# A change to a kernel

A Trainium2 kernel in raw Bass. Each change is traced through the code before it is run; then its result is given, and at the end why.

## The inputs

From the reference program:

~~~python
D_MODEL = 1024
BATCH = 1
SEQ = 512
DEPTH = 1
CHUNK = 64
N_MEM = 256
EPS = 1e-6
ROPE_THETA = 10000.0
NEG = -1e30
A_HEADS = 4
A_DK = 64
A_DV = 2 * A_DK
A_QK_W = A_HEADS * 2 * A_DK
A_WIDTH = A_HEADS * A_DV
Q_BLOCK = 128
B_HEADS = 8
B_DH = 64
B_WIDTH = B_HEADS * B_DH
B_LEFT_CHUNKS = 8
B_MAX_REL = 256
X_HEADS = 4
X_DH = D_MODEL // X_HEADS
D_FF = -(-(8 * D_MODEL) // (3 * 256)) * 256
OFF_QA = 0
OFF_KA = OFF_QA + A_QK_W
OFF_VA = OFF_KA + A_QK_W
OFF_QB = OFF_VA + A_WIDTH
OFF_KB = OFF_QB + B_WIDTH
OFF_VB = OFF_KB + B_WIDTH
OFF_GA = OFF_VB + B_WIDTH
OFF_GB = OFF_GA + D_MODEL
IN_COLS = OFF_GB + D_MODEL
GRID_W = 64
CTX_LEN = 256
D_HYENA = 512
D_GLA = D_MODEL - D_HYENA
GLA_HEADS = 4
GLA_DK = D_GLA // 2
GLA_DV = D_GLA
GLA_HEAD_DK = GLA_DK // GLA_HEADS
GLA_HEAD_DV = GLA_DV // GLA_HEADS
GATE_RANK = 16
GATE_NORMALIZER = 16.0
GLA_CHUNK = 64
SHORT_CONV = 3
FILTER_EMB = 33
FILTER_BANDS = (FILTER_EMB - 1) // 2
FILTER_HIDDEN = 64
FAST_DECAY_PCT = 0.3
def setup_inputs(seed=0):
    out = dict(first_inputs(seed))
    for name, value in second_inputs(seed + 1).items():
        if name != "x":
            out[name + "_2"] = value
    return out
def setup_inputs(seed=0):
    import zlib
    import numpy as np
    out = dict(_drawn_inputs(seed))
    spreads = {}
    factors = {'lam_k1': 3.595,
     'lam_q2': 3.807,
     'rel_bias': 8.0,
     'norm_cross_g': 8.0,
     'norm_mem_g': 6.595,
     'ctx_2': 3.68,
     'c_ctx_2': 4.791,
     'conv_b_2': 3.777,
     'gk_b_fwd_2': 8.0,
     'gk_w_bwd_2': 3.787,
     'gk_b_bwd_2': 8.0,
     'gla_norm_2': 8.0,
     'norm_ffn_g': 5.65,
     'norm_mlp_2': 3.799}
    for name, (base, spread) in spreads.items():
        noise = np.random.default_rng([zlib.crc32(name.encode()), seed]).standard_normal(out[name].shape)
        drawn = base * np.exp(spread * noise) if base else spread * noise
        out[name] = __import__('jax').numpy.asarray(drawn.astype(out[name].dtype))
    for name, factor in factors.items():
        out[name] = (out[name] * factor).astype(out[name].dtype)
    return out
~~~

## The kernel

This version passes the check below. Parts that the changes do not touch are left out, as marked.

~~~python
from contextlib import ExitStack
import concourse.bass as bass
import numpy as np
from concourse import mybir
ALU = mybir.AluOpType
ACT = mybir.ActivationFunctionType
AX = mybir.AxisListType
F32 = mybir.dt.float32
F32R = mybir.dt.float32r
P = 128
D = 1024
DT = D // P
S = 512
ST = S // P
# ... lines 15 to 18 left out
NCH = S // CHUNK
A_HEADS, A_DK = 4, 64
B_HEADS, B_DH = 8, 64
X_HEADS = 4
D_FF = 2816
FT = D_FF // P
# ... lines 25 to 29 left out
HT = D_HY // P
G_HEADS = 4
RANK = 16
# ... lines 33 to 40 left out
SLOTS = 3
SLAB_KT = 8
# ... lines 43 to 47 left out
VEC_AT, _at = {}, 0
for _name, _n in VEC_ROWS:
    VEC_AT[_name] = _at
# ... lines 51 to 53 left out
class Stage:
    def __init__(self, name, n, kt, source, unroll=3):
        self.name, self.n, self.kt, self.source, self.unroll, self.base = name, n, kt, source, unroll, 0
class Pos:
    def __init__(self, stage, it, j, lo):
        self.it, self.j, self.lo = it, j, lo
        self.pair = it * (stage.unroll // 2) + (lo + j) // 2
        self.i = it * stage.unroll + (lo + j)
        b = stage.base + lo + j
        self.slot = b % SLOTS
        self.turn = it * (stage.unroll // SLOTS) + b // SLOTS
        self.u = self.i + stage.base
def each_unit(eng, stage, body, lo=0, hi=None):
# ... lines 67 to 81 left out
class Own:
    def __init__(self, eng, sem):
        self.eng, self.sem, self.n, self.at = eng, sem, 0, 0
    def mark(self, ins):
        ins.then_inc(self.sem, 1)
        self.n += 1
    def settle(self):
        self.eng.wait_ge(self.sem, self.at + self.n)
    def step(self, ins):
        self.mark(ins)
        self.settle()
# ... lines 93 to 96 left out
def build(nc, t, out):
    ctx = ExitStack()
    with ctx:
        top = [16512]
        def place(name, shape, dt=F32, at=None):
            size = int(np.prod(shape[1:])) * 4
            if at is None:
                at = top[0]
                top[0] += (size + 31) // 32 * 32
            assert at + size <= 229344, (name, at + size)
            return nc.alloc_sbuf_tensor_at(name, shape, dt, offset=at)
        def sem(name):
            return ctx.enter_context(nc.semaphore(name))
        raw = [place(f"raw{i}", [P, SLAB_KT, P]) for i in range(SLOTS)]
        WH = [place(f"WH{i}", [P, SLAB_KT, P], F32R) for i in range(SLOTS)]
        WL = [place(f"WL{i}", [P, SLAB_KT, P], F32R) for i in range(SLOTS)]
        x = place("x", [P, DT, S])
        h_at = top[0]
        hH = place("hH", [P, DT, S], F32R)
        hL = place("hL", [P, DT, S], F32R)
        r = place("r", [P, S])
        acc = place("acc", [P, S])
        tmp = [place(f"tmp{i}", [P, S]) for i in range(4)]
        ident = place("ident", [P, P])
        ones = place("ones", [P, P])
        swap = place("swap", [P, P])
# ... lines 123 to 128 stand in the diff
        lam_s = place("lam_s", [P, 8])
        tiny = place("tiny", [P, 16])
        mask_row = place("mask_row", [1, P + CHUNK])
        nrm = place("nrm", [P, HT])
        gate_w = place("gate_w", [2 * RANK, 2, 256])
        Z = top[0]
        def z(name, kb, shape, dt=F32):
            return place(name, shape, dt, at=Z + int(kb * 1024))
# ... lines 137 to 141 left out
        kB = z("kB", 24, [P, 4, S])
        vA = z("vA", 32, [P, ST, S])
        vB = z("vB", 40, [P, ST, S])
        gates = z("gates", 48, [P, 2 * DT, S])
        tok = z("tok", 48, [P, ST, D])
# ... lines 147 to 153 stand in the diff
        pA = [hz(f"pA{i}", 16 + 4 * i, [P, 2, S]) for i in range(2)]
        pB = [hz(f"pB{i}", 16 + 2 * i, [P, S]) for i in range(4)]
        mgH = z("mgH", 0, [P, DT, S], F32R)
        mgL = z("mgL", 16, [P, DT, S], F32R)
        memtok = z("memtok", 32, [P, 2, D])
# ... lines 159 to 164 left out
        oH = z("oH", 0, [P, DT, S], F32R)
        oL = z("oL", 16, [P, DT, S], F32R)
# ... lines 167 to 219 left out
        YH = z("YH", 57, [P, 2 * HT, S], F32R)
        YL = z("YL", 40, [P, 2 * HT, S], F32R)
        yt = z("yt", 16, [P, HT, S])
        yH = z("yH", 0, [P, DT, S], F32R)
        yL = z("yL", 73, [P, DT, S], F32R)
        mH = [z(f"mH{i}", 32 * i, [P, DT, S], F32R) for i in range(2)]
        mL = [z(f"mL{i}", 32 * i + 16, [P, DT, S], F32R) for i in range(2)]
        final = z("final", 64, [P, ST, D])
# ... lines 228 to 233 stand in the diff
            return lambda pos: v[:, :, bass.ds(pos.i * P + c0 * P, P)]
# ... lines 235 to 240 stand in the diff
        up_b = t["w_up_b"][0].rearrange("(k p) n -> p k n", p=P)
        w_in2 = t["w_in_2"][0]
        w_m1, w_m2 = t["w_mlp1_2"][0], t["w_mlp2_2"][0]
        gates_slab = w_in2.rearrange("(k p) n -> p k n", p=P)[:, :, N_IN_2 - 2 * RANK:N_IN_2]
        stages = [
            Stage("rope", 8, DT, columns(w_in)),
            Stage("va", 4, DT, columns(w_in, c0=8)),
# ... lines 248 to 253 stand in the diff
            Stage("mv", 8, DT, columns(w_ckv, c0=8)),
            Stage("cq", 8, DT, columns(t["w_cq"][0])),
            Stage("co", 8, DT, columns(t["w_co"][0])),
            Stage("gu", 44, DT, pairs(gu[:, :, 0:D_FF], gu[:, :, D_FF:2 * D_FF]), 6),
            Stage("dn0", 8, 8, columns(t["w_down"][0], 0, 8)),
            Stage("dn1", 8, 7, columns(t["w_down"][0], 8, 7)),
            Stage("dn2", 8, 7, columns(t["w_down"][0], 15, 7)),
# ... lines 261 to 280 left out
        for s_ in stages:
            s_.base = total
            total += s_.n
        st = {s_.name: s_ for s_ in stages}
        all_units = [(s_, i) for s_ in stages for i in range(s_.n)]
        width = lambda s_: 2 * RANK if s_.name == "grp" else P
        slab_in = [sem(f"slab_in{i}") for i in range(SLOTS)]
        high_done = sem("high_done")
        low_done = sem("low_done")
        unit_done = sem("unit_done")
        bank_free = sem("bank_free")
        res = {n: sem("res_" + n) for n in
               ("rope", "up", "out", "co", "gu", "dn2", "wo", "m1", "m2_3")}
        tok_in, const_in, vec_in, lam_in, rope_in, rel_in = (
            sem(n) for n in ("tok_in", "const_in", "vec_in", "lam_in", "rope_in", "rel_in"))
        vec_t, vec_ok, x_t, x_sq, x_c, x_acc, stat_sum, stat_v, stat_r = (
            sem(n) for n in ("vec_t", "vec_ok", "x_t", "x_sq", "x_c", "x_acc", "stat_sum",
                             "stat_v", "stat_r"))
        silu_c, rel_ok, rel_out, rel_back, rel_mm, bias_ok = (
# ... lines 300 to 307 stand in the diff
        head_sq, head_mm, head_v, head_r = (sem(n) for n in ("head_sq", "head_mm", "head_v", "head_r"))
        y_ok, silu_done, mem_in, own_v, own_a, mod_ok = (
            sem(n) for n in ("y_ok", "silu_done", "mem_in", "own_v", "own_a", "mod_ok"))
        ctx_in, gate_in, gla_in, filt_in = (sem(n) for n in ("ctx_in", "gate_in", "gla_in", "filt_in"))
        fx_ok, fx_sq, fx_acc, md_t, md_h, md_ok = (
            sem(n) for n in ("fx_ok", "fx_sq", "fx_acc", "md_t", "md_h", "md_ok"))
        g_mm, g_y, g_ln, g_cum, g_ex, g_arg, g_ex2, g_qk, g_done = (
            sem("gla_" + n) for n in ("mm", "y", "ln", "cum", "ex", "arg", "ex2", "qk", "done"))
        kend_mm, kend_kept, state_mm, state_ok, fb_mm, att_ok, o_mm, o_sq = (
            sem(n) for n in ("kend_mm", "kend_kept", "state_mm", "state_ok", "fb_mm", "att_ok", "o_mm", "o_sq"))
        gh_mm, gh_v, gh_r, gh_y = (sem("gla_head_" + n) for n in ("mm", "v", "r", "y"))
        f_mm, f_arg, f_sin, f_out = (sem("filt_" + n) for n in ("mm", "arg", "sin", "out"))
        ab_done, ab_sq, ab_h, ab_l, nrm_mm, nrm_v, nrm_r = (
            sem(n) for n in ("ab_done", "ab_sq", "ab_h", "ab_l", "nrm_mm", "nrm_v", "nrm_r"))
        w_ok, wt_mm, wt_h, wt_l, y_t, y_h, y_l, yt_mm, y2_ok = (
            sem(n) for n in ("w_ok", "wt_mm", "wt_h", "wt_l", "y_t", "y_h", "y_l", "yt_mm", "y2_ok"))
# ... lines 324 to 329 stand in the diff
                return vec[:, c + i:c + i + 1]
            return vec[:, c:c + 8][:, bass.ds(i, 1)]
        ATT = {"a": (A_HEADS * ST, 2, 3), "b": (B_HEADS * ST, 3, 4), "c": (X_HEADS * ST, 3, 4)}
        def keys_of(kind, qt):
            return 2 if kind == "c" else qt + 1
# ... lines 335 to 337 left out
        def _(sp):
            sp.dma_start(tok[:], t["x"][0].rearrange("(t p) d -> p t d", p=P)).then_inc(tok_in, 16)
            for k, dst in enumerate((ident, swap, anti)):
                sp.dma_start(dst[:], t["k_square"][k]).then_inc(const_in, 16)
            def stream(stage, lo=0, hi=None):
# ... lines 343 to 364 stand in the diff
            for name in ("out", "mk", "mv", "cq"):
                stream(st[name])
            sp.wait_ge(bank_free, st["cq"].base)
            sp.dma_start(ctxtok[:], t["ctx_2"][0].rearrange("(t p) d -> p t d", p=P)).then_inc(ctx_in, 16)
            for name in ("co", "gu", "dn0", "dn1", "dn2"):
                stream(st[name])
            stream(st["hyp"])
            sp.wait_ge(unit_done, st["hyp"].base)
            sp.dma_start(masks[:], t["k_square"][3:5].rearrange("k p c -> p k c")).then_inc(gla_in, 16)
            sp.dma_start(reset[:], t["k_reset"]).then_inc(gla_in, 16)
# ... lines 375 to 377 left out
            sp.wait_ge(g_done, 4)
            sp.dma_start(zT[:], t["k_z"]).then_inc(filt_in, 16)
            sp.dma_start(fw[0:EMB, 0, :], t["filt_w1_2"][0]).then_inc(filt_in, 16)
            sp.dma_start(fw[:, 1, :], t["filt_w2_2"][0]).then_inc(filt_in, 16)
            sp.dma_start(fw[:, 2, :], t["filt_w3_2"][0]).then_inc(filt_in, 16)
            sp.dma_start(fout[:], t["filt_wout_2"][0]).then_inc(filt_in, 16)
            for k, name in enumerate(("filt_b1_2", "filt_b2_2", "filt_b3_2", "filt_freq_2")):
                sp.dma_start(fvec[:, k:k + 1], t[name].rearrange("a p -> p a")).then_inc(filt_in, 16)
            sp.dma_start(decay[:], t["k_decay"].rearrange("(t p) c -> p t c", p=P)).then_inc(filt_in, 16)
# ... lines 387 to 389 left out
            for k in range(2):
                c = slice(k * D // 2, (k + 1) * D // 2)
                sp.wait_ge(fin_c, (k + 1) * DT // 2)
                sp.dma_start(out[0].rearrange("(t p) d -> p t d", p=P)[:, :, c], final[:, :, c]).then_inc(fin_out, 16)
            sp.wait_ge(fin_out, 32)
        @block.gpsimd
        def _(pool):
# ... lines 397 to 404 left out
            pool.dma_start(hankel[:], bass.AP(bias_dram, MAX_REL - P + 1, [[1, P], [768, B_HEADS], [1, S]])).then_inc(rel_back, 16)
            def low(stage):
                n = width(stage)
                def one(pos):
                    pool.wait_ge(high_done, pos.u + 1)
                    pool.tensor_tensor(WL[pos.slot][:, 0:stage.kt, 0:n], raw[pos.slot][:, 0:stage.kt, 0:n],
                                       WH[pos.slot][:, 0:stage.kt, 0:n].bitcast(F32),
                                       ALU.subtract).then_inc(low_done, 1)
# ... lines 413 to 416 left out
        def _(act):
# ... lines 418 to 449 left out
            def high_at(u, result=None):
                if u < len(all_units):
                    high(all_units[u][0], u % SLOTS, u // SLOTS, result, u - SLOTS + 1)
            def prep(tiles, n0, keep):
                n = tiles * P
                for k in range(DT):
                    act.wait_ge(x_t, n0 + k + 1)
                    if k >= 2:
                        act.wait_ge(x_acc, n0 + k - 1)
                    dst = keep[:, k, :] if keep is not None else tmp[k % 2][:, 0:n]
                    act.activation(dst, bank(3 + k % 2, n), ACT.Copy).then_inc(x_c, 1)
                    act.wait_ge(x_c, n0 + k + 1)
                    act.activation(tmp[2 + k % 2][:, 0:n], dst, ACT.Square).then_inc(x_sq, 1)
            def stat(name, dst, n=S):
                act.wait_ge(stat_v, stat_no[name] + 1)
                act.activation(dst[:, 0:n], tmp[3][:, 0:n], ACT.Sqrt).then_inc(stat_r, 1)
            def finish(stat_name):
                stat(stat_name, r)
                for k in range(DT):
                    act.wait_ge(fin_t, k + 1)
                    act.activation(final[:, :, k * P:(k + 1) * P],
                                   bank(3 + k % 2).rearrange("p (t c) -> p t c", c=P), ACT.Copy).then_inc(fin_c, 1)
# ... lines 472 to 475 left out
            act.activation(cS[:, :, 0], vec[:, VEC_AT["c_2"]:VEC_AT["c_2"] + DT], ACT.Silu).then_inc(silu_c, 1)
            act.activation(cS[:, :, 1], vec[:, VEC_AT["c_ctx_2"]:VEC_AT["c_ctx_2"] + DT], ACT.Silu).then_inc(silu_c, 1)
            act.wait_ge(lam_ok, 2)
            act.activation(lam_s[:, 2:4], lam_s[:, 0:2], ACT.Exp).then_inc(lam_exp, 1)
            stat("x", r)
            follow(st["rope"])
            def keep_v(dst, n0, which, tt=ST):
                def one(i):
                    act.wait_ge(v_turned, n0 + i + 1)
                    act.activation(dst[:, 0:tt, i * P:(i + 1) * P],
                                   bank(5 + (n0 + i) % 2, tt * P).rearrange("p (t c) -> p t c", c=P),
                                   ACT.Copy).then_inc(v_kept, 1)
                return one
            def values(stage, dst, n0, tt=ST):
                one = keep_v(dst, n0, stage, tt)
                for i in range(stage.n):
                    high_at(stage.base + i + SLOTS)
                    if i >= 1:
                        one(i - 1)
                one(stage.n - 1)
            values(st["va"], vA, 0)
            follow(st["qkb"])
            values(st["vb"], vB, 4)
# ... lines 499 to 504 stand in the diff
                for s_ in range(items + lag):
                    if s_ < items:
                        n, qt = s_, s_ % ST
                        nk = keys_of(kind, qt) * P
                        act.wait_ge(maxed[kind], n + 1)
                        for c in range(comps):
                            j = 2 * (n % 2) + c
                            if kind == "a":
                                src, dst = bank(3 + j, nk), pA[n % 2][:, c, 0:nk]
# ... lines 514 to 516 left out
                            elif kind == "b":
                                src, dst, scale = pB[n % 4][:, 0:nk], pB[n % 4][:, 0:nk], 1.0
                            else:
                                src, dst, scale = bank(3 + n % 4, nk), pC[n % 4][:, 0:nk], 1.0 / 16
# ... lines 521 to 527 left out
                    if m >= 0:
                        h, qt = m // ST, m % ST
                        kn = keys_of(kind, qt)
                        act.wait_ge(turned[kind], m + 1)
                        if h >= 2:
                            act.wait_ge(pv_done[kind], h - 1)
                        dst = (pcT if kind == "c" else attT)[h % 2]
# ... lines 535 to 542 stand in the diff
            act.wait_ge(y_ok, 2)
            prep(2, 8, None)
            stat("mem", rm, MEM)
            follow(st["up"])
            follow(st["out"])
# ... lines 548 to 556 left out
            def silu(pos):
                if (pos.lo + pos.j) % 2 == 0:
                    act.wait_ge(bank_free, pos.u + 1)
                    act.activation(tmp[pos.slot][:], tmp[pos.slot][:], ACT.Silu).then_inc(silu_done, 1)
# ... lines 561 to 570 left out
            def modulate(n0, n, shift, dh):
                for k in range(DT):
                    act.wait_ge(md_t, n0 + k + 1)
# ... lines 574 to 578 left out
            def keep_gla_v(i):
# ... lines 580 to 582 left out
                act.activation(vGc[:, :, c], bank(7, MEM).rearrange("p (t c) -> p t c", c=P), ACT.Copy).then_inc(v_kept, 1)
# ... lines 584 to 656 left out
            for tt in range(HT):
                act.wait_ge(wt_mm, tt + 1)
                act.activation(wtH[:, tt, :], bank(3 + tt), ACT.Copy).then_inc(wt_h, 1)
            for i in range(8):
                high_at(st["uu"].base + i + SLOTS)
                if i >= 4:
# ... lines 663 to 665 left out
                    act.activation(YH[:, HT + k, :], tmp[2 * (k % 2) + 1][:], ACT.Copy).then_inc(y_h, 1)
# ... lines 667 to 674 left out
        def _(pe):
# ... lines 676 to 679 left out
            pe.transpose(ps[:, 4, 0:n], vecload[0:n, 1, :], ident[0:n, 0:n]).then_inc(vec_t, 1)
            def prep(src, tiles, n0):
                for k in range(DT):
                    if n0 == 0 and k == 0:
                        pe.wait_ge(vec_ok, 1)
                    if k >= 2:
                        pe.wait_ge(x_c, n0 + k - 1)
# ... lines 687 to 689 left out
            def stat(name, ready, value, n=S):
                pe.wait_ge(ready, value)
                pe.matmul(bank(7, n), ones[:], acc[:, 0:n], start=True, stop=True).then_inc(stat_sum, 1)
            def unit(pos, stage, rh, rl, n=S, m=P, extra=None):
                pe.wait_ge(low_done, pos.u + 1)
                if not isinstance(pos.u, int) or pos.u >= SLOTS:
                    pe.wait_ge(bank_free, pos.u - (SLOTS - 1))
                for dst, rh_, rl_, n_ in [(bank(pos.slot, n, m), rh, rl, n)] + ([extra(pos)] if extra else []):
                    k = 0
                    for w, a in ((WH, rh_), (WH, rl_), (WL, rh_)):
                        for q in range(stage.kt):
                            ins = pe.matmul(dst, w[pos.slot][:, q, 0:m], a[:, q, :], start=(k == 0),
# ... lines 702 to 707 stand in the diff
            def finish(stat_name):
                for k in range(DT):
                    pe.wait_ge(fin_h, k + 1)
                    if k >= 2:
                        pe.wait_ge(fin_c, k - 1)
                    for i in range(ST):
                        ins = pe.transpose(ps[:, 3 + k % 2, i * P:(i + 1) * P], tmp[k % 2][:, i * P:(i + 1) * P], ident[:])
# ... lines 715 to 728 left out
            for i in range(stage.n + 1):
                if i < stage.n:
                    unit(Pos(stage, 0, i, 0), stage, hH, hL)
                if i >= 1:
                    pe.wait_ge(bank_free, stage.base + i)
# ... lines 734 to 736 left out
            def turn_v(n0, i, tt=ST, src=None):
                pe.wait_ge(bank_free, n0[0] + i + 1)
# ... lines 739 to 744 left out
            def values(name, rh, rl, c0, n=S):
                stage = st[name]
                for i in range(stage.n + 1):
                    if i < stage.n:
                        unit(Pos(stage, 0, i, 0), stage, rh, rl, n)
                    if i >= 1:
                        turn_v((stage.base, c0), i - 1, n // P)
            values("va", hH, hL, 0)
# ... lines 753 to 767 stand in the diff
                    if s_ < items:
                        n, h, qt = s_, s_ // ST, s_ % ST
                        nk = keys_of(kind, qt) * P
                        q = slice(qt * P, (qt + 1) * P)
                        if kind == "a":
                            if n >= 2:
                                pe.wait_ge(exped["a"], n - 1)
                            for c in range(2):
                                rows = slice(64 * c, 64 * c + 64)
                                dst = ps[:, 3 + 2 * (n % 2) + c, 0:nk]
# ... lines 778 to 780 left out
                        elif kind == "b":
                            if n >= 4:
                                pe.wait_ge(maxed["b"], n - 3)
                            rows = slice(64 * (h % 2), 64 * (h % 2) + 64)
                            ins = pe.matmul(bank(3 + n % 4, nk), qB[rows, h // 2, q], kB[rows, h // 2, 0:nk],
                                            start=True, stop=True)
                        else:
                            if n >= 4:
                                pe.wait_ge(exped["c"], n - 3)
                            for j in range(2):
                                ins = pe.matmul(bank(3 + n % 4, nk), qc[:, 2 * h + j, q], kc[:, 2 * h + j, :],
# ... lines 792 to 798 stand in the diff
                        if m >= 2:
                            pe.wait_ge(kept[kind], m - 1)
                        src = {"a": lambda c: pA[m % 2][:, 0, c], "b": lambda c: pB[m % 4][:, c],
                               "c": lambda c: pC[m % 4][:, c]}[kind]
                        for b in range(keys_of(kind, m % ST)):
                            ins = pe.transpose(ps[:, (7, 2)[m % 2], b * P:(b + 1) * P], src(slice(b * P, (b + 1) * P)), ident[:])
                        ins.then_inc(turned[kind], 1)
                    if m >= 1 and m % ST == 0:
                        h = m // ST - 1
                        pe.wait_ge(kept[kind], ST * (h + 1))
                        if kind == "c":
                            if h >= 1:
                                pe.wait_ge(pv_out["c"], 2 * h)
# ... lines 812 to 815 left out
                        else:
                            if kind == "a":
                                if h >= 1:
                                    pe.wait_ge(pv_out["a"], h)
                                v, c, rows = vA, slice(h * P, (h + 1) * P), slice(0, P)
                            else:
                                if h >= 2 and h % 2 == 0:
                                    pe.wait_ge(pv_out["b"], h // 2)
                                v, c, rows = vB, slice(h * B_DH, (h + 1) * B_DH), slice(64 * (h % 2), 64 * (h % 2) + 64)
                            for b in range(ST):
# ... lines 826 to 836 stand in the diff
            for h in range(A_HEADS):
                pe.wait_ge(head_sq, h + 1)
                pe.matmul(bank(3 + h), ones[:], tmp[h][:], start=True, stop=True).then_inc(head_mm, 1)
            pe.wait_ge(mem_in, 16)
            pe.wait_ge(head_v, A_HEADS)
            prep(memtok, 2, 8)
            stat("mem", x_acc, 2 * DT, MEM)
            pe.wait_ge(y_ok, 2)
# ... lines 845 to 852 stand in the diff
            values("mv", memH, memL, 8, MEM)
            units("cq", hH, hL)
            pe.wait_ge(bank_free, st["co"].base)
            pe.wait_ge(v_kept, 16)
            attend("c")
# ... lines 858 to 877 stand in the diff
                stage = st[name]
                return lambda pos: unit(pos, stage, hH, hL, S, width(stage),
                                        lambda pos: (bank(3 + pos.slot, MEM, width(stage)), cH, cL, MEM))
            each_unit(pe, st["kp"], with_context("kp"))
            stage = st["vp"]
            one = with_context("vp")
            for i in range(stage.n + 1):
                if i < stage.n:
                    one(Pos(stage, 0, i, 0))
                if i >= 1:
                    c = i - 1
                    pe.wait_ge(bank_free, stage.base + c + 1)
# ... lines 890 to 897 left out
            pe.wait_ge(bank_free, st["sa"].base)
# ... lines 899 to 916 left out
            for g in range(4):
# ... lines 918 to 920 left out
                for half in range(2):
                    h = 2 * (g % 2) + half
                    rows = slice(64 * half, 64 * half + 64)
# ... lines 924 to 935 left out
            for s_ in range(G_HEADS + 2):
                if s_ < G_HEADS:
                    h = s_
                    rows = slice(64 * (h % 2), 64 * (h % 2) + 64)
# ... lines 940 to 949 left out
                if 0 <= h < G_HEADS:
                    rows = slice(64 * (h % 2), 64 * (h % 2) + 64)
# ... lines 952 to 993 left out
            units("sa", abH[:, 0], abL[:, 0])
            units("sb", abH[:, 1], abL[:, 1])
            pe.wait_ge(w_ok, HT)
            for tt in range(HT):
                for i in range(HT):
                    ins = pe.transpose(ps[:, 3 + tt, i * P:(i + 1) * P], wk[:, i, tt * P:(tt + 1) * P], ident[:])
# ... lines 1000 to 1023 stand in the diff
        def _(dve):
            own = Own(dve, own_v)
            def taken(u):
                dve.wait_ge(bank_free, u + 1)
            def stat(name, n=S):
                dve.wait_ge(stat_sum, stat_no[name] + 1)
                own.step(dve.tensor_scalar(tmp[3][:, 0:n], bank(7, n), 1.0 / D, EPS, ALU.mult, ALU.add))
# ... lines 1031 to 1034 left out
            def prep(tiles, n0, kept_, g, dh, dl):
                n = tiles * P
                own.step(dve.memset(acc[:], 0.0))
                for k in range(DT):
                    dve.wait_ge(x_sq, n0 + k + 1)
# ... lines 1040 to 1043 left out
                    dve.tensor_tensor(acc[:, 0:n], acc[:, 0:n], tmp[2 + k % 2][:, 0:n], ALU.add).then_inc(x_acc, 1)
                    dve.wait_ge(x_acc, n0 + k + 1)
# ... lines 1046 to 1060 left out
            for c in range(2):
                own.step(dve.tensor_tensor(lam_parts[:, 2 * c, :], lam_parts[:, 2 * c, :], lam_parts[:, 2 * c + 1, :], ALU.mult))
                dve.reduce_sum(lam_s[:, c:c + 1], lam_parts[:, 2 * c, :], AX.X).then_inc(lam_ok, 1)
            prep(ST, 0, x, "norm_mix_g", hH, hL)
            dve.wait_ge(lam_exp, 1)
# ... lines 1066 to 1078 left out
            for i in range(stage.n + 1):
                if i < stage.n:
                    u = stage.base + i
                    dve.wait_ge(unit_done, u + 1)
                    dve.tensor_tensor(tmp[i % 2][:], bank(u % SLOTS), r[:], ALU.mult).then_inc(bank_free, 1)
                    taken(u)
                if i >= 1:
# ... lines 1086 to 1089 left out
                    dve.tensor_tensor((qA if k < 4 else kA)[:, k % 4, :], tmp[2][:], tmp[3][:], ALU.add).then_inc(roped, 1)
                    dve.wait_ge(roped, k + 1)
            def times_r(stage, dst, rr=r, n=S, buffers=None):
                def one(pos):
                    dve.wait_ge(unit_done, pos.u + 1)
                    if buffers:
                        buffers(pos)
                    dve.tensor_tensor(dst(pos), bank(pos.slot, n), rr[:, 0:n], ALU.mult).then_inc(bank_free, 1)
                return one
            def values(name, c0, rr=r, n=S):
                stage = st[name]
                for i in range(stage.n):
                    u = stage.base + i
                    dve.wait_ge(unit_done, u + 1)
                    if i >= 2:
# ... lines 1105 to 1110 stand in the diff
                    u = st["qkb"].base + half + i
                    dve.wait_ge(unit_done, u + 1)
                    dve.tensor_tensor(dst[:, i, :], bank(u % SLOTS), r[:], ALU.mult).then_inc(bank_free, 1)
            values("vb", 4)
            stage = st["gate"]
            def gate_buffer(pos):
                if not isinstance(pos.i, int) or pos.i >= SLOTS:
                    dve.wait_ge(sig_done, pos.i - (SLOTS - 1))
            each_unit(dve, stage, times_r(stage, lambda pos: tmp[pos.slot][:], buffers=gate_buffer), 0, 3)
            each_unit(dve, stage, times_r(stage, lambda pos: tmp[pos.slot][:], buffers=gate_buffer), 3)
            def attend(kind):
                items, lag, _ahead = ATT[kind]
                for s_ in range(items + 1 + (lag + ST + 3)):
# ... lines 1124 to 1143 left out
                    if 0 <= n < items:
# ... lines 1145 to 1147 left out
                        if kind == "a":
# ... lines 1149 to 1151 left out
                            dve.scalar_tensor_tensor(pA[n % 2][:, 0, 0:nk], pA[n % 2][:, 0, 0:nk], tiny[:, 8 + k:9 + k],
                                                     pA[n % 2][:, 1, 0:nk], ALU.mult, ALU.add).then_inc(normed[kind], 1)
# ... lines 1154 to 1158 left out
                    if m >= 1 and m % ST == 0 and m // ST <= items // ST:
                        h = m // ST - 1
                        if kind == "a":
                            dve.wait_ge(pv_done["a"], h + 1)
                            dve.tensor_copy(qA[:, h, :], bank(0)).then_inc(pv_out["a"], 1)
                        elif kind == "b" and h % 2 == 1:
                            dve.wait_ge(pv_done["b"], h + 1)
                            dve.tensor_copy(qB[:, h // 2, :], bank(0)).then_inc(pv_out["b"], 1)
                        elif kind == "c":
                            dve.wait_ge(pv_done["c"], h + 1)
                            for j in range(2):
                                own.step(dve.tensor_copy(tmp[j][:], bank(j)))
                                own.step(dve.tensor_scalar(oH[:, 2 * h + j, :], tmp[j][:], 1.0, None, ALU.mult))
                                dve.tensor_tensor(oL[:, 2 * h + j, :], tmp[j][:], oH[:, 2 * h + j, :].bitcast(F32),
# ... lines 1173 to 1183 stand in the diff
            dve.wait_ge(pv_out["b"], B_HEADS // 2)
            for k in range(4):
                ins = split(qB[:, k, :], hH[:, 4 + k, :], hL[:, 4 + k, :])
            ins.then_inc(y_ok, 1)
            for h in range(A_HEADS):
                dve.wait_ge(head_mm, h + 1)
                own.step(dve.tensor_scalar(tmp[h][:], bank(3 + h), 1.0 / P, EPS, ALU.mult, ALU.add))
# ... lines 1191 to 1201 left out
            n0 = own.n
            def merge(pos):
                dve.wait_ge(unit_done, pos.u + 1)
                if (pos.lo + pos.j) % 2 == 0:
                    dve.tensor_tensor(tmp[pos.slot][:], bank(pos.slot), gates[:, 0:DT][:, bass.ds(pos.pair, 1), :][:, 0],
                                      ALU.mult).then_inc(bank_free, 1)
                else:
                    own.group(n0, pos.pair, 2)
                    dve.tensor_tensor(tmp[3][:], bank(pos.slot), gates[:, DT:2 * DT][:, bass.ds(pos.pair, 1), :][:, 0],
                                      ALU.mult).then_inc(bank_free, 1)
# ... lines 1212 to 1214 left out
                    split(tmp[3][:], h_, l_).then_inc(res["up"], 1)
                    dve.wait_ge(res["up"], pos.pair + 1)
            each_unit(dve, stage, merge)
            own.leave(n0 + 2 * DT)
            def residual(stage, scale=None, g=None, squares=True, done=None):
# ... lines 1220 to 1222 left out
                n0 = own.n
                def one(pos):
                    own.group(n0, pos.i, per)
                    xm = x[:, bass.ds(pos.i, 1), :][:, 0]
                    dve.wait_ge(unit_done, pos.u + 1)
                    if scale is None:
                        dve.tensor_tensor(xm, bank(pos.slot), xm, ALU.add).then_inc(bank_free, 1)
                    else:
                        dve.scalar_tensor_tensor(xm, bank(pos.slot), scale(pos.i), xm, ALU.mult, ALU.add).then_inc(bank_free, 1)
# ... lines 1232 to 1235 left out
                    if g is None:
                        own.settle()
                        dve.tensor_tensor(acc[:], acc[:], tmp[0][:], ALU.add).then_inc(res[done], 1)
                        dve.wait_ge(res[done], pos.i + 1)
                        return
                    own.step(dve.tensor_scalar(tmp[1][:], xm, vcol(g, pos.i), None, ALU.mult))
                    own.mark(dve.tensor_tensor(acc[:], acc[:], tmp[0][:], ALU.add))
                    h_, l_ = (y_[:, bass.ds(pos.i, 1), :][:, 0] for y_ in (hH, hL))
                    split(tmp[1][:], h_, l_).then_inc(res[done], 1)
                    dve.wait_ge(res[done], pos.i + 1)
                if g is not None:
# ... lines 1247 to 1252 stand in the diff
            one = times_r(stage, lambda pos: kc[:, bass.ds(pos.i, 1), :][:, 0], rm, MEM)
            each_unit(dve, stage, one, 0, 3)
            stat("cross")
            each_unit(dve, stage, one, 3)
            values("mv", 8, rm, MEM)
# ... lines 1258 to 1270 left out
            n0 = own.n
            def swiglu(pos):
                dve.wait_ge(unit_done, pos.u + 1)
                if (pos.lo + pos.j) % 2 == 0:
                    dve.tensor_tensor(tmp[pos.slot][:], bank(pos.slot), r[:], ALU.mult).then_inc(bank_free, 1)
                else:
                    own.group(n0, pos.pair, 2)
                    dve.tensor_tensor(tmp[3][:], bank(pos.slot), r[:], ALU.mult).then_inc(bank_free, 1)
# ... lines 1279 to 1282 left out
                    split(tmp[3][:], h_, l_).then_inc(res["gu"], 1)
                    dve.wait_ge(res["gu"], pos.pair + 1)
# ... lines 1285 to 1292 left out
            for k in range(DT + 1):
                if k < DT:
                    dve.scalar_tensor_tensor(x[:, k, :], x[:, k, :], vcol("norm_final_g", k), r[:], ALU.mult, ALU.mult).then_inc(fx_ok, 1)
                if k >= 1:
                    dve.wait_ge(fx_sq, k)
                    dve.tensor_tensor(acc[:], acc[:], tmp[(k - 1) % 3][:], ALU.add).then_inc(fx_acc, 1)
# ... lines 1299 to 1384 left out
            for g in range(4):
                dve.wait_ge(state_mm, g + 1)
                order = range(NCH) if g < 2 else range(NCH - 1, -1, -1)
# ... lines 1388 to 1458 left out
            base = st["sa"].base
# ... lines 1460 to 1473 left out
            base = st["uu"].base
# ... lines 1475 to 1501 left out
            base = st["inv"].base
# ... lines 1503 to 1585 left out
    for name, value in given.items():
# ... lines 1587 to 1597 left out
~~~

## The check

Each version is built for the chip and then run in the instruction-level simulator with its race detector on. The run must end, and the outputs must be finite and agree with the reference within bounds. A version can fail by a data race, a semaphore race, a deadlock, NaN or inf, wrong values, a read of memory that it has not written, or a refusal by the build. The simulator fills memory that was never written with NaN and refuses most reads of bytes that still belong to an earlier tile.

## Change 1, to the kernel above

~~~diff
--- before.py
+++ after.py
@@ -123,6 +123,7 @@
         anti = place("anti", [P, P])
         vec = place("vec", [P, VECS])
         cS = place("cS", [P, DT, 2])
+        cR = place("cR", [P, DT, 4], F32R)
         mod = place("mod", [P, 48, 2])
         gain = place("gain", [P, 3, DT])
         lam_parts = place("lam_parts", [P, 4, A_DK])
@@ -147,7 +148,8 @@
         rope = z("rope", 64, [P, 2, S])
         vecload = z("vecload", 68, [P, 2, P])
         bias_t = z("bias_t", 80, [P, B_HEADS, S])
-        adaW = [z(f"adaW{i}", 96 + 4 * i, [P, DT, P]) for i in range(2)]
+        rows = [z(f"rows{i}", 96 + 2 * i, [4, S]) for i in range(4)]
+        mod_rows = z("mod_rows", 96, [48, 4, P])
         hankel = z("hankel", 0, [P, B_HEADS, S])
         rel_ext = z("rel_ext", 16, [B_HEADS, 768])
         attT = [hz(f"attT{i}", 8 * i, [P, ST, S]) for i in range(2)]
@@ -228,6 +230,7 @@
         ps = ctx.enter_context(nc.psum_tensor("ps", [P, 8, S], F32))
         def bank(i, n=S, m=P):
             return ps[0:m, i, 0:n]
+        mod_dram = nc.dram_tensor("mod_rows_dram", (4, 6 * D), F32, kind="Internal")
         bias_dram = nc.dram_tensor("bias_ext", (B_HEADS, 768), F32, kind="Internal")
         def columns(w, k0=0, kt=DT, c0=0):
             v = w.rearrange("(k p) n -> p k n", p=P)[:, k0:k0 + kt, :]
@@ -235,6 +238,7 @@
         def pairs(even, odd):
             return lambda pos: (odd if (pos.lo + pos.j) % 2 else even)[:, :, bass.ds(pos.pair * P, P)]
         w_in = t["w_in"][0]
+        w_ada = t["w_ada_2"][0].rearrange("(k p) n -> p k n", p=P)
         w_ckv = t["w_ckv"][0]
         gu = t["w_gate_up"][0].rearrange("(k p) n -> p k n", p=P)
         up_a = t["w_up_a"][0].rearrange("(k p) n -> p k n", p=P)
@@ -248,6 +252,8 @@
             Stage("qkb", 8, DT, columns(w_in, c0=12)),
             Stage("vb", 4, DT, columns(w_in, c0=20)),
             Stage("gate", 16, DT, columns(w_in, c0=24)),
+            Stage("ada", 48, DT, lambda pos: w_ada[:, 2 * (pos.j % 4):2 * (pos.j % 4) + 2,
+                                                   bass.ds((pos.it * 3 + pos.j // 4) * S, S)], 12),
             Stage("up", 16, 4, pairs(up_a, up_b), 6),
             Stage("out", 8, DT, columns(t["w_out"][0])),
             Stage("mk", 8, DT, columns(w_ckv)),
@@ -300,8 +306,9 @@
             sem(n) for n in ("silu_c", "rel_ok", "rel_out", "rel_back", "rel_mm", "bias_ok"))
         rot_done, roped, v_turned, v_kept, sig_done = (
             sem(n) for n in ("rot_done", "roped", "v_turned", "v_kept", "sig_done"))
-        ada_in = [sem(f"ada_in{i}") for i in range(2)]
-        ada_mm, lam_exp, lam_ok = sem("ada_mm"), sem("lam_exp"), sem("lam_ok")
+        cond_ok, mod_in, mod_mm, lam_exp, lam_ok = (
+            sem(n) for n in ("cond_ok", "mod_in", "mod_mm", "lam_exp", "lam_ok"))
+        row_out = [sem(f"row_out{i}") for i in range(4)]
         scored, maxed, exped, normed, turned, kept, pv_done, pv_out = (
             {k: sem(f"{k}_{n}") for k in "abc"} for n in
             ("scored", "maxed", "exped", "normed", "turned", "kept", "pv_done", "pv_out"))
@@ -324,6 +331,8 @@
         fin_h, fin_t, fin_c, fin_out = (sem(n) for n in ("fin_h", "fin_t", "fin_c", "fin_out"))
         STATS = ["x", "mem", "cross", "ctx", "ffn", "fin1", "mix2", "mlp2", "fin2"]
         stat_no = {n: i for i, n in enumerate(STATS)}
+        def wide(a):
+            return a[:].rearrange("p (a b) c -> p a (b c)", a=2)
         def vcol(name, i=0):
             c = VEC_AT[name]
             if isinstance(i, int):
@@ -343,22 +352,16 @@
                 def load(pos):
                     if not isinstance(pos.u, int) or pos.u >= SLOTS:
                         sp.wait_ge(low_done, pos.u - (SLOTS - 1))
-                    sp.dma_start(raw[pos.slot][:, 0:stage.kt, 0:width(stage)],
-                                 stage.source(pos)).then_inc(slab_in[pos.slot], 16)
+                    dst = wide(raw[pos.slot]) if stage.name == "ada" else raw[pos.slot][:, 0:stage.kt, 0:width(stage)]
+                    sp.dma_start(dst, stage.source(pos)).then_inc(slab_in[pos.slot], 16)
                 each_unit(sp, stage, load, lo, hi)
             for name in ("rope", "va", "qkb", "vb", "gate"):
                 stream(st[name])
-            stream(st["up"], 0, 3)
             sp.wait_ge(const_in, CONSTS_IN)
             for d, name in enumerate(("gk_w_fwd_2", "gk_w_bwd_2")):
                 sp.dma_start(gate_w[d * RANK:(d + 1) * RANK, d, :], t[name][0]).then_inc(gate_in, 16)
-            w_ada = t["w_ada_2"][0].rearrange("(k p) n -> p k n", p=P)
-            for j in range(2):
-                sp.dma_start(adaW[j][:], w_ada[:, :, j * P:(j + 1) * P]).then_inc(ada_in[j], 16)
-            with sp.Fori(2, 47, 2) as a:
-                for j in range(2):
-                    sp.wait_ge(ada_mm, a + (j - 1))
-                    sp.dma_start(adaW[j][:], w_ada[:, :, bass.ds((a + j) * P, P)]).then_inc(ada_in[j], 16)
+            stream(st["ada"])
+            stream(st["up"], 0, 3)
             sp.wait_ge(pv_out["b"], B_HEADS // 2)
             sp.dma_start(memtok[:], t["mem"][0].rearrange("(t p) d -> p t d", p=P)).then_inc(mem_in, 16)
             stream(st["up"], 3)
@@ -499,6 +502,15 @@
             def sigmoid(pos):
                 act.activation(gates[:, bass.ds(pos.i, 1), :], tmp[pos.slot][:], ACT.Sigmoid).then_inc(sig_done, 1)
             follow(st["gate"], sigmoid, bank_free)
+            def ada_step(i):
+                high_at(st["ada"].base + i + SLOTS)
+                if i % 4 == 3:
+                    b = i // 4
+                    if b >= 4:
+                        act.wait_ge(row_out[b % 4], 16 * (b // 4))
+                    act.activation(rows[b % 4][:], bank(1, S, 4), ACT.Copy).then_inc(bank_free, 4)
+                    act.wait_ge(bank_free, st["ada"].base + 4 * b + 4)
+                    act.dma_start(mod_dram[:, b * S:(b + 1) * S], rows[b % 4][:]).then_inc(row_out[b % 4], 16)
             def attend(kind):
                 items, lag, ahead = ATT[kind]
                 comps = 2 if kind == "a" else 1
@@ -535,8 +547,13 @@
                         act.activation(dst[:, 0:kn, qt * P:(qt + 1) * P],
                                        bank((7, 2)[m % 2], kn * P).rearrange("p (t c) -> p t c", c=P),
                                        ACT.Copy).then_inc(kept[kind], 1)
+                    if kind != "c" and s_ < items:
+                        ada_step(s_ + (0 if kind == "a" else A_HEADS * ST))
             attend("a")
             attend("b")
+            for i in range(4):
+                act.wait_ge(row_out[i], 16 * 3)
+            act.dma_start(mod_rows[:], mod_dram[:, :].rearrange("c (m p) -> m c p", p=P)).then_inc(mod_in, 16)
             for h in range(A_HEADS):
                 act.wait_ge(head_v, h + 1)
                 act.activation(tmp[h][:], tmp[h][:], ACT.Sqrt).then_inc(head_r, 1)
@@ -702,6 +719,25 @@
                                             stop=(k == 3 * stage.kt - 1))
                             k += 1
                 ins.then_inc(unit_done, 1)
+            def opening(name, rh, rl, order, ready, n=S):
+                stage = st[name]
+                first = [Pos(stage, 0, j, 0) for j in range(SLOTS)]
+                pe.wait_ge(low_done, stage.base + SLOTS)
+                pe.wait_ge(bank_free, stage.base)
+                for c, (value, q) in enumerate(order):
+                    if value:
+                        pe.wait_ge(ready, value)
+                    for pos in first:
+                        for e, (w, a) in enumerate(((WH, rh), (WH, rl), (WL, rh))):
+                            ins = pe.matmul(bank(pos.slot, n), w[pos.slot][:, q, :], a[:, q, :],
+                                            start=(c == 0 and e == 0), stop=(c == stage.kt - 1 and e == 2))
+                        if c == stage.kt - 1:
+                            ins.then_inc(unit_done, 1)
+            def after_opening(name, rh, rl, order, ready):
+                opening(name, rh, rl, order, ready)
+                units(name, rh, rl, S, SLOTS)
+            def tiles(n0=0, n=DT):
+                return [(n0 + k + 1, k) for k in range(n)]
             def units(name, rh, rl, n=S, lo=0, hi=None):
                 stage = st[name]
                 each_unit(pe, stage, lambda pos: unit(pos, stage, rh, rl, n), lo, hi)
@@ -753,15 +789,17 @@
             units("qkb", hH, hL)
             values("vb", hH, hL, 4)
             units("gate", hH, hL)
-            slab = [0]
-            def ada():
-                a = slab[0]
-                slab[0] += 1
-                pe.wait_ge(ada_in[a % 2], 16 * (a // 2 + 1))
-                for k in range(DT):
-                    ins = pe.matmul(ps[:, 1, 2 * a:2 * a + 2], adaW[a % 2][:, k, :], cS[:, k, :],
-                                    start=(k == 0), stop=(k == DT - 1), skip_group_check=True)
-                ins.then_inc(ada_mm, 1)
+            def ada(i):
+                u = st["ada"].base + i
+                pe.wait_ge(low_done, u + 1)
+                if i % 4 == 0 and i:
+                    pe.wait_ge(bank_free, u)
+                for q in range(2):
+                    for w in (WH, WL):
+                        k = 2 * (i % 4) + q
+                        ins = pe.matmul(bank(1, S, 4), cR[:, k, :], wide(w[u % SLOTS])[:, q, :],
+                                        start=(k == 0 and w is WH), stop=(k == DT - 1 and w is WL))
+                ins.then_inc(unit_done, 1)
             def attend(kind):
                 items, lag, _ahead = ATT[kind]
                 for s_ in range(items + lag + 1):
@@ -792,7 +830,7 @@
                                                 start=(j == 0), stop=(j == 1))
                         ins.then_inc(scored[kind], 1)
                         if kind != "c":
-                            ada()
+                            ada(s_ + (0 if kind == "a" else A_HEADS * ST))
                     m = s_ - lag
                     if 0 <= m < items:
                         pe.wait_ge(normed[kind], m + 1)
@@ -826,11 +864,11 @@
                                 ins = pe.matmul(ps[rows, 0, b * P:S], v[:, b, c], attT[h % 2][:, b, b * P:S],
                                                 start=(b == 0), stop=True, skip_group_check=True)
                         ins.then_inc(pv_done[kind], 1)
-            pe.wait_ge(bank_free, st["up"].base)
+            pe.wait_ge(bank_free, st["ada"].base)
             pe.wait_ge(roped, 8)
             pe.wait_ge(v_kept, 8)
             pe.wait_ge(bias_ok, B_HEADS)
-            pe.wait_ge(silu_c, 2)
+            pe.wait_ge(cond_ok, 1)
             attend("a")
             pe.wait_ge(pv_out["a"], A_HEADS)
             attend("b")
@@ -845,8 +883,11 @@
             stage = st["up"]
             each_unit(pe, stage, lambda pos: unit(pos, stage, *(
                 (hH[:, 4:8], hL[:, 4:8]) if (pos.lo + pos.j) % 2 else (hH[:, 0:4], hL[:, 0:4]))))
-            pe.wait_ge(res["up"], DT)
-            units("out", mgH, mgL)
+            pe.wait_ge(mod_in, 16)
+            for c in range(4):
+                ins = pe.transpose(ps[:, 3, c * 48:(c + 1) * 48], mod_rows[:, c, :], ident[0:48, 0:48])
+            ins.then_inc(mod_mm, 1)
+            after_opening("out", mgH, mgL, tiles(), res["up"])
             units("mk", memH, memL, MEM, 0, 3)
             stat("cross", res["out"], DT)
             units("mk", memH, memL, MEM, 3)
@@ -858,20 +899,18 @@
             pe.wait_ge(ctx_in, 16)
             prep(ctxtok, 2, 16)
             stat("ctx", x_acc, 3 * DT, MEM)
-            pe.wait_ge(pv_out["c"], 2 * X_HEADS)
-            units("co", oH, oL)
-            pe.wait_ge(res["co"], DT)
-            units("gu", hH, hL, S, 0, 1)
+            after_opening("co", oH, oL, tiles(), pv_out["c"])
+            opening("gu", hH, hL, tiles(), res["co"])
             stat("ffn", res["co"], DT)
-            units("gu", hH, hL, S, 1)
-            pe.wait_ge(res["gu"], FT)
+            units("gu", hH, hL, S, SLOTS)
+            pe.wait_ge(res["gu"], 15)
             units("dn0", fH[:, 0:8], fL[:, 0:8])
             units("dn1", fH[:, 8:15], fL[:, 8:15])
+            pe.wait_ge(res["gu"], FT)
             units("dn2", fH[:, 15:22], fL[:, 15:22])
             stat("fin1", res["dn2"], DT)
             stat("mix2", fx_acc, DT)
-            pe.wait_ge(md_ok, DT)
-            units("hyp", hH, hL)
+            after_opening("hyp", hH, hL, tiles(), md_ok)
             units("qp", hH, hL)
             pe.wait_ge(md_ok, 2 * DT)
             def with_context(name):
@@ -1000,24 +1039,22 @@
                 ins.then_inc(wt_mm, 1)
             pe.wait_ge(wt_l, HT)
             units("uu", wtH, wtL)
-            pe.wait_ge(y_l, HT)
-            units("inv", YH, YL)
+            after_opening("inv", YH, YL, [(k + 1 if not j else 0, HT * j + k) for k in range(HT) for j in range(2)], y_l)
             pe.wait_ge(bank_free, st["wo"].base)
             for c in range(HT):
                 for tt in range(HT):
                     ins = pe.transpose(ps[:, 3 + c, tt * P:(tt + 1) * P], yt[:, tt, c * P:(c + 1) * P], ident[:])
                 ins.then_inc(yt_mm, 1)
-            pe.wait_ge(y2_ok, DT)
-            units("wo", yH, yL)
+            after_opening("wo", yH, yL, [(k + 1, (k + HT) % DT) for k in range(DT)], y2_ok)
             stat("mlp2", res["wo"], DT)
-            pe.wait_ge(md_ok, 3 * DT)
             for name, q in (("m1_0", 0), ("m1_1", 1), ("m2_0", 0), ("m1_2", 2), ("m2_1", 1), ("m1_3", 3),
                             ("m2_2", 2), ("m2_3", 3)):
-                if name[1] == "1":
+                if name == "m1_0":
+                    after_opening(name, hH, hL, tiles(2 * DT), md_ok)
+                elif name[1] == "1":
                     units(name, hH, hL)
                 else:
-                    pe.wait_ge(res["m1"], DT * (q + 1))
-                    units(name, mH[q % 2], mL[q % 2])
+                    after_opening(name, mH[q % 2], mL[q % 2], tiles(DT * q), res["m1"])
             stat("fin2", res["m2_3"], DT)
             finish("fin2")
         @block.vector
@@ -1105,6 +1142,9 @@
                         dve.wait_ge(v_turned, c0 + i - 1)
                     dve.tensor_tensor(tmp[i % 2][:, 0:n], bank(u % SLOTS, n), rr[:, 0:n], ALU.mult).then_inc(bank_free, 1)
                 dve.wait_ge(v_turned, c0 + stage.n)
+            dve.wait_ge(silu_c, 2)
+            own.step(dve.tensor_scalar(cR[:, :, 0:2], cS[:], 1.0, None, ALU.mult))
+            dve.tensor_tensor(cR[:, :, 2:4], cS[:], cR[:, :, 0:2].bitcast(F32), ALU.subtract).then_inc(cond_ok, 1)
             values("va", 0)
             for half, dst in ((0, qB), (4, kB)):
                 for i in range(4):
@@ -1173,11 +1213,6 @@
                                                   ALU.subtract).then_inc(pv_out["c"], 1)
             attend("a")
             attend("b")
-            dve.wait_ge(ada_mm, 48)
-            for c in range(2):
-                ins = dve.tensor_tensor(mod[:, :, c], ps[:, 1, 0:96].rearrange("p (m c) -> p m c", c=2)[:, :, c],
-                                        vec[:, VEC_AT["b_ada_2"]:VEC_AT["b_ada_2"] + 48], ALU.add)
-            ins.then_inc(mod_ok, 1)
             dve.wait_ge(pv_out["a"], A_HEADS)
             for h in range(A_HEADS):
                 dve.tensor_tensor(tmp[h][:], qA[:, h, :], qA[:, h, :], ALU.mult).then_inc(head_sq, 1)
@@ -1247,6 +1282,14 @@
                     per = 4
                 each_unit(dve, stage, one)
                 own.leave(n0 + per * stage.n)
+            dve.wait_ge(mod_mm, 1)
+            for c in range(2):
+                own.step(dve.tensor_tensor(mod[:, :, c], ps[:, 3, c * 48:(c + 1) * 48],
+                                           vec[:, VEC_AT["b_ada_2"]:VEC_AT["b_ada_2"] + 48], ALU.add))
+                ins = dve.tensor_tensor(mod[:, :, c], ps[:, 3, (2 + c) * 48:(3 + c) * 48], mod[:, :, c], ALU.add)
+                if c == 0:
+                    own.step(ins)
+            ins.then_inc(mod_ok, 1)
             residual(st["out"], g="norm_cross_g", done="out")
             dve.wait_ge(stat_r, 2)
             stage = st["mk"]
~~~

### Trace

**Step 1, the hunks.**
- cR [P,8,4] F32R is added below Z.
- adaW goes. rows0..3 [4,512] at 96..104 KiB and mod_rows [48,4,128] at 96 KiB arrive.
- mod_dram is new, as is `wide`; `w_ada` moves out of the SP block.
- Stage "ada" has 48 units, unroll 12, and sits between gate and up.
- Semaphores cond_ok, mod_in, mod_mm and row_out[4] replace ada_in and ada_mm.
- SP streams ada, then up 0..3.
- ACT gets `ada_step`, the row DMAs and the reload.
- PE gets `opening`, a new `ada(i)`, four mod_rows transposes, and finer waits for out, co, gu, dn, hyp, inv, wo and m1/m2.
- DVE builds cR and forms mod later, from bank 3.

**Step 2, space.** Start 16512. raw, WH and WL add 36864: 53376. x: 69760. hH and hL: 102528. r and acc: 106624. tmp: 114816. ident, ones, swap and anti: 116864. The rest is cS 64, cR 128, mod 384, gain 96, lam_parts 1024, lam_s 32, tiny 64, mask_row 768, nrm 32, gate_w 2048, giving 121504 plus vec. VECS is not printed, but vec arrives through vecload [P,2,P], so at most 256 columns, 1024 bytes: Z ≤ 122528. rows3 ends at Z + 106496 ≤ 229024, under 229344. The printed tiles fit.

**Step 3, stage arithmetic.** Bases: rope 0, va 8, qkb 12, vb 20, gate 24, ada 40, up 88, out 104. Unroll 12 is a multiple of SLOTS, so slots stay static in the loop: unit 40 slot 1, unit 87 slot 0. The source at it=0, j=0 is k 0..1, columns 0..511; j=5 is k 2..3, block 1; it=3, j=11 is k 6..7, block 11. `wide(raw)` is [P,2,512], the same shape as the source. High and low passes cover kt=8, n=128, the whole slab.

**Step 4, does the weight ring advance during attention?** ACT calls `high_at(base+i+SLOTS)` for i = 0..47. i=0 prepares unit 43, with count argument 41, which is unit 40 done. i=47 prepares unit 90, the third of up, where `follow(st["up"])` takes over. Units 40..42 come from follow(gate)'s lookahead. PE `ada(i)` needs low_done 41+i, raised from an ACT step three earlier. PE i=4 waits bank_free 44, from ACT step 3; ACT step 3 needs only PE work of steps up to 3. At i=47 the same distance holds. PV's `kept` wait refers to items an earlier ACT step kept. No cycle appears.

**Step 5, bank 1 and bank_free.** PE waits bank_free 40 before attention, so gate readers are finished. Scores use banks 3..6, transposes 7 and 2, PV 0, ada 1. ACT reads bank 1 on block ends; the high helper's body is left out, but the count it receives for i=3 is 44, all four units. Could DVE and ACT increments of bank_free mix? DVE ends at 40 before ada begins. ACT takes 44..88. DVE's next increment follows unit_done 89, and PE unit 88 first waits bank_free 86, which only ACT's final 88 satisfies. No mixed wait. An increment of 4 is larger than the Trainium skill's quick reference of compute semaphores by 1; the same library writes other multiples for DMA, and nothing printed refuses it. This remains a small risk.

**Step 6, operands and arithmetic.** Stationary cR[:,k,:] is [128,4], moving is [128,512] F32R, output [4,512] is exactly one bank. start falls on k=0 with WH, stop on k=7 with WL. Rows 0,1 carry the high condition and rows 2,3 the residual, each times WH+WL. DVE adds row c, bias and row 2+c, so both halves are included. cR's first half is settled before the subtract reads it, and PE waits cond_ok. silu_c comes from ACT before the lam Exp that DVE has already awaited.

**Step 7, rows and DRAM.** Block 4 waits row_out[0] ≥ 16, block 8 ≥ 32; each semaphore has one DMA in flight. ACT waits for its own copy through bank_free before `act.dma_start`. Three blocks per buffer give 48, and ACT waits `16 * 3` on all four before reading mod_dram and overwriting rows0 with mod_rows. This meets the skill's DMA rule of waiting for the full completion count. mod_rows lives at 96..98 KiB until the up stage ends; memH and the tiles of lines 159 to 164 are left out, so their overlap is not judged. Printed neighbours are gates 48..80 and bias_t 80..96. `rows` is also a local in PE, but ada_step stands in ACT, whose printed lines do not rebind it.

**Step 8, mod.** PE waits mod_in, then transposes [48,128] four times into bank 3, columns 0..191. Bank 3's earlier readers are the head statistics (`head_v`) and ACT's mem copies, covered by stat "mem" at x_acc 16. DVE waits mod_mm; each dependent add is settled. One PSUM input per instruction. Later bank 3 writers follow DVE bank_free counts issued after mod.

**Step 9, opening.** low_done base+3 needs only the prior stage's last unit. bank_free base needs only its drained banks. Three groups stay open in three different banks, so no first_mm clears another's bits. Units then resume at 3.
- out: res["up"] rises per pair, after the low half of that tile.
- co: pv_out["c"] rises per 2h+j. Are banks 0 and 1 of head 3 drained when only value 1 is awaited? PE has first passed stat "ctx" at x_acc 24, which DVE raises in its ctx prep; its place after attend("c") is in left-out lines, though PE's own order matches.
- gu: bank_free 144 and res["co"] per tile. stat "ffn" needs no further unit, and DVE needs only units 0..2 afterwards, so no cycle.

**Step 10, later openings.** dn0 and dn1 read fH tiles 0..14, guarded by 15; dn2 waits 22. hyp uses md_ok 1..8, m1_0 17..24, and m2_q res["m1"] 8q+1..8q+8. m2_0 waits for m1_1's banks, which DVE frees without m2_0. inv takes tiles k and 4+k at y_l k+1; the old threshold of four for eight tiles supports one increment per pair. wo takes tiles 4..7 first; the y2_ok order is left out.

**Step 11, weighing.** No printed line gives a fault. The riskiest new access is the bank 1 accumulation drained by ACT beside attention, closed by `pe.wait_ge(bank_free, u)` and the unit_done count in high_at. Remaining risks are unseen overlaps at 96 KiB and the tile order of y2_ok. The forecast is that it passes.

Verdict before the run: it passes the check (chance of passing: 77 in 100).

### Result

The version passed the check.

## Why change 1 passed

A near version failed with a semaphore race:

~~~text
SemaphoreRace: Activation (I-2678) waits for semaphore $143 row_out >= 16, which can be met by Activation (I-2514) (incremented it to 16) and also by Activation (I-2649) (incremented it to 64): on hardware the wait may pass after either.
~~~

From that version to this one:

~~~diff
--- before.py
+++ after.py
@@ -307,6 +307,7 @@
         rot_done, roped, v_turned, v_kept, sig_done = (
             sem(n) for n in ("rot_done", "roped", "v_turned", "v_kept", "sig_done"))
-        cond_ok, row_out, mod_in, mod_mm, lam_exp, lam_ok = (
-            sem(n) for n in ("cond_ok", "row_out", "mod_in", "mod_mm", "lam_exp", "lam_ok"))
+        cond_ok, mod_in, mod_mm, lam_exp, lam_ok = (
+            sem(n) for n in ("cond_ok", "mod_in", "mod_mm", "lam_exp", "lam_ok"))
+        row_out = [sem(f"row_out{i}") for i in range(4)]
         scored, maxed, exped, normed, turned, kept, pv_done, pv_out = (
             {k: sem(f"{k}_{n}") for k in "abc"} for n in
@@ -507,8 +508,8 @@
                     b = i // 4
                     if b >= 4:
-                        act.wait_ge(row_out, 16 * (b - 3))
+                        act.wait_ge(row_out[b % 4], 16 * (b // 4))
                     act.activation(rows[b % 4][:], bank(1, S, 4), ACT.Copy).then_inc(bank_free, 4)
                     act.wait_ge(bank_free, st["ada"].base + 4 * b + 4)
-                    act.dma_start(mod_dram[:, b * S:(b + 1) * S], rows[b % 4][:]).then_inc(row_out, 16)
+                    act.dma_start(mod_dram[:, b * S:(b + 1) * S], rows[b % 4][:]).then_inc(row_out[b % 4], 16)
             def attend(kind):
                 items, lag, ahead = ATT[kind]
@@ -551,5 +552,6 @@
             attend("a")
             attend("b")
-            act.wait_ge(row_out, 16 * 12)
+            for i in range(4):
+                act.wait_ge(row_out[i], 16 * 3)
             act.dma_start(mod_rows[:], mod_dram[:, :].rearrange("c (m p) -> m c p", p=P)).then_inc(mod_in, 16)
             for h in range(A_HEADS):
~~~

The place most easily broken is the reuse of the four `rows` buffers. ACT writes `rows[b % 4]` at block 4 while the DMA that block 0 issued from the same buffer may still be reading it.

In this version `act.wait_ge(row_out[b % 4], 16 * (b // 4))` reads a semaphore that only that buffer's DMAs raise. Block 4 waits for 16 on `row_out[0]` and block 8 for 32. Block 4's DMA is issued only after the wait for block 0's, so each semaphore has one DMA in flight and each value has one source. Three blocks per buffer give 48, the `16 * 3` awaited before `mod_dram` is read back.

The near version had one `row_out` and waited `16 * (b - 3)`, which is 16 at block 4, with the DMAs of blocks 0 to 3 possibly all in flight. The message says I-2514 raised it to 16 and I-2649 to 64, and either could meet the wait. These are likely the DMAs of blocks 0 and 3. The deciding rule is in the message and in the Trainium skill's DMA page: DMAs complete in no fixed order and early engine completions of a later one fill the count, so a wait that counts only some of the DMAs in flight needs a semaphore that the others do not raise, unless their increments are ordered after the wait or after the counted ones. On a chip the shared wait could let ACT overwrite a row still being read (not run).

The trace in hindsight. The forecast was right. Step 7 decided it: it counted 16, 32 and 48 per buffer and noted "each semaphore has one DMA in flight", which is exactly the property the near version lacked. Step 11 nevertheless named bank 1 as the riskiest access, a choice the near run does not support.

Steps 2, 5, 7, 9 and 10 leaned on left-out lines: the size of `vec`, the high helper's body, tiles near 96 KiB, DVE's order after `attend("c")`, and the `y_l` and `y2_ok` order. The pass settles, for the simulator only, the increment of 4, those overlaps and those orders.

To carry over. When a change rotates several buffers through DMAs from one queue, check that every increment which a buffer's reuse wait does not count is ordered after the wait or after the increments it counts, as one semaphore per buffer with one DMA in flight ensures; a partial count shared by several outstanding DMAs does not say which one finished.
